# A change to a kernel

A Trainium2 kernel in raw Bass. Each change is traced through the code before it is run; then its result is given, and at the end why.

## The inputs

From the reference program:

~~~python
D_MODEL = 1024
BATCH = 1
SEQ = 512
DEPTH = 1
D_A = 512
HEAD_DIM_A = 128
N_HEADS_A = D_A // HEAD_DIM_A
CHUNK_A = 64
N_HEADS_B = 8
HEAD_DIM_B = 64
D_B = N_HEADS_B * HEAD_DIM_B
IDX_HEADS = 8
IDX_DIM = 64
TOPK_MAX = 256
Q_BLOCK = 128
N_BUCKETS = 32
MAX_DISTANCE = 128
ALPHA = (2 * DEPTH) ** 0.25
BETA = (8 * DEPTH) ** -0.25
LN_EPS = 1e-5
RMS_EPS = 1e-6
SPLITS = [D_A, D_A, D_A, D_A, D_B, D_B, D_B, D_B, IDX_HEADS * IDX_DIM, IDX_DIM, IDX_HEADS, D_MODEL, D_MODEL]
N_IN = sum(SPLITS)
kernel_name = "hgrn2_dsa_gated_hybrid_deepnorm"
_drawn_inputs = setup_inputs
def setup_inputs(seed: int = 0) -> dict:
    key = jax.random.key(seed)
    ks = jax.random.split(key, 12)
    f32 = jnp.float32
    x = jax.random.normal(ks[0], (BATCH, SEQ, D_MODEL), f32)
    w_in = jax.random.normal(ks[1], (DEPTH, D_MODEL, N_IN), f32) * D_MODEL ** -0.5
    b_in = jax.random.normal(ks[2], (DEPTH, N_IN), f32) * 0.02
    w_up_a = jax.random.normal(ks[3], (DEPTH, D_A, D_MODEL), f32) * (D_A ** -0.5) * BETA
    w_up_b = jax.random.normal(ks[4], (DEPTH, D_B, D_MODEL), f32) * (D_B ** -0.5) * BETA
    w_out = jax.random.normal(ks[5], (DEPTH, D_MODEL, D_MODEL), f32) * (D_MODEL ** -0.5) * BETA
    lb_logits = jax.random.normal(ks[6], (DEPTH, D_A), f32) * 0.5
    norm_a_g = 1.0 + 0.02 * jax.random.normal(ks[7], (DEPTH, D_A), f32)
    rel_bias = jax.random.normal(ks[8], (N_BUCKETS, N_HEADS_B), f32) * 0.5
    ln_g = 1.0 + 0.02 * jax.random.normal(ks[9], (DEPTH, D_MODEL), f32)
    ln_b = 0.02 * jax.random.normal(ks[10], (DEPTH, D_MODEL), f32)
    return {"x": x, "w_in": w_in, "b_in": b_in, "w_up_a": w_up_a, "w_up_b": w_up_b, "w_out": w_out,
            "lb_logits": lb_logits, "norm_a_g": norm_a_g, "rel_bias": rel_bias, "ln_g": ln_g, "ln_b": ln_b}
def setup_inputs(seed=0):
    import zlib
    import numpy as np
    out = dict(_drawn_inputs(seed))
    spreads = {}
    factors = {'b_in': 8.0,
     'w_up_b': 2.876,
     'norm_a_g': 8.0,
     'rel_bias': 8.0,
     'ln_g': 2.845,
     'ln_b': 2.92}
    for name, (base, spread) in spreads.items():
        noise = np.random.default_rng([zlib.crc32(name.encode()), seed]).standard_normal(out[name].shape)
        drawn = base * np.exp(spread * noise) if base else spread * noise
        out[name] = __import__('jax').numpy.asarray(drawn.astype(out[name].dtype))
    for name, factor in factors.items():
        out[name] = (out[name] * factor).astype(out[name].dtype)
    return out
~~~

## The kernel

This version passes the check below. Parts that the changes do not touch are left out, as marked.

~~~python
from contextlib import ExitStack
import numpy as np
import concourse.bass as bass
from concourse import mybir
F32 = mybir.dt.float32
F32R = mybir.dt.float32r
I32 = mybir.dt.int32
ALU = mybir.AluOpType
ACT = mybir.ActivationFunctionType
P = 128
D_MODEL, SEQ, DEPTH = 1024, 512, 1
D_A = D_B = 512
HEADS_A, HEADS_B, HEADS_I = 4, 8, 8
TOPK = min(256, SEQ // 4)
BUCKETS, MAX_DISTANCE = 32, 128
ALPHA = (2 * DEPTH) ** 0.25
LN_EPS, RMS_EPS = 1e-5, 1e-6
KT = D_MODEL // P
TB = SEQ // P
UW = 256
QSCALE = 64 ** -0.5
WSCALE = HEADS_I ** -0.5
NEG = -1e30
TAKEN = -3e38
F_FLOOR = -40.0
SEG = 64
NSEG = SEQ // SEG
LEVELS = (64, 32, 16, 8, 4, 2, 1)
UNITS = ["kiwi", "qi0", "qi1", "zb0", "zb1", "za0", "za1", "qb0", "kb0", "vb0", "qb1", "kb1", "vb1",
         "ia0", "ia1", "fa0", "qa0", "fa1", "qa1", "ga0", "ga1", "ga2", "ga3",
         "gb0", "gb1", "up0", "gb2", "up1", "gb3", "up2", "up3"]
NMAIN = len(UNITS)
NOUT = 4
NU = NMAIN + NOUT
COLUMNS = {"qa": 0, "fa": 512, "ia": 1024, "za": 1536, "qb": 2048, "kb": 2560, "vb": 3072, "zb": 3584,
           "qi": 4096, "ki": 4608, "wi": 4672, "ga": 4680, "gb": 5704}
WKI = 64 + HEADS_I
NPROJ = [sum(not n.startswith("up") for n in UNITS[:u]) for u in range(NMAIN + 1)]
DOTS = [(b, h) for b in range(1, TB) for h in range(HEADS_I)]
ITEMS = [(b, 4 * g + h) for g in range(2) for b in range(TB) for h in range(4)]
GROUPS = [(g, b) for g in range(2) for b in range(TB)]
QK0 = len(DOTS)
TREE0 = QK0 + len(ITEMS)
N_CONSTS = 6
T5W = SEQ + P
TREE = [("diag", 0), ("diag", 1), ("lv", 0), ("128", 0), ("256", 0), ("256", 1),
        ("lv", 1), ("lv", 2), ("lv", 3), ("lv", 4), ("lv", 5), ("lv", 6)]
NTREE = len(TREE)
Q_DOTS = 4 * 3
Q_ITEM = [39 + i if i < 16 else 55 + 2 * (i - 16) // 3 for i in range(len(ITEMS))]
Q_GROUP = [Q_ITEM[4 * n + 3] + 3 for n in range(len(GROUPS))]
Q_TREE = (73, 83)
Q_MERGE = 4 * UNITS.index("gb0")
TURNS = sorted([(q + 1, 0, i) for i, q in enumerate(Q_ITEM)] + [(q, 1, n) for n, q in enumerate(Q_GROUP)])
TURNS = [t[1:] for t in TURNS]
ROUNDS = TOPK // 8
def topk_rounds():
    plan = {}
    for b, first, per in ((1, 17, 2), (2, 25, 2), (3, 33, 1.5)):
        for r in range(ROUNDS):
            plan.setdefault(first + int(r / per), []).append((b, r))
    return plan
def lvl_item(pair, lv):
    return TREE0 + NTREE * pair + TREE.index(("lv", lv))
def hybrid_kernel(nc, x_t, x_tok, w_units, w_kiwi, b_cols, b_ia, b_vb, lb_cols, g_cols, rel_bias,
                  ln_g, ln_b, one_hot, ident, causal, tree_masks, out):
    with ExitStack() as ctx:
        def sb(name, shape, dt=F32, stack=ctx):
            return stack.enter_context(nc.sbuf_tensor(name, shape, dt))
        def sem(name):
            return ctx.enter_context(nc.semaphore(name))
        x_hi, x_lo = (sb(n, [P, KT, SEQ], F32R) for n in ("x_hi", "x_lo"))
        w_raw = sb("w_raw", [P, 2, KT * UW])
        w_hi, w_lo = (sb(n, [P, 2, KT, UW], F32R) for n in ("w_hi", "w_lo"))
# ... lines 75 to 78 left out
        bias = sb("bias", [P, 2 * NMAIN])
        bias_q = sb("bias_q", [P, 2 * NMAIN])
        bias_ia, bias_vb = sb("bias_ia", [P, D_A]), sb("bias_vb", [P, D_B])
        w_idx = sb("w_idx", [P, TB, HEADS_I])
        lb = sb("lb", [P, 7, HEADS_A])
        g_a = sb("g_a", [P, HEADS_A])
        eps = sb("eps", [P, 2])
        best8 = sb("best8", [P, 8])
        nmax = sb("nmax", [P, 2])
        prob_sum, prob_rcp = sb("prob_sum", [P, 2, 4]), sb("prob_rcp", [P, 2, 4])
        stats, aggr, rstd = sb("stats", [P, TB, 2, 6]), sb("aggr", [P, TB, 2]), sb("rstd", [P, TB, 2])
        z_a = sb("z_a", [P, HEADS_A, SEQ])
        z_b = sb("z_b", [P, HEADS_B // 2, SEQ])
        U1 = 78 * 1024 + 512
        with ExitStack() as s:
            q_idx = sb("q_idx", [P, 4, SEQ], stack=s)
            k_idx = sb("k_idx", [P, SEQ], stack=s)
            score = {b: sb(f"score{b}", [P, (b + 1) * P], stack=s) for b in range(1, TB)}
            relus = sb("relus", [P, 2, SEQ], stack=s)
            q_b, k_b = sb("q_b", [P, 4, SEQ], stack=s), sb("k_b", [P, 4, SEQ], stack=s)
            v_b = sb("v_b", [P, TB, D_B], stack=s)
            t5 = sb("t5", [P, HEADS_B, SEQ], stack=s)
            pen = {b: sb(f"pen{b}", [P, (b + 1) * P], stack=s) for b in range(1, TB)}
            logit = sb("logit", [P, 2, SEQ], stack=s)
            prob = sb("prob", [P, 2, SEQ], stack=s)
            prob_t = sb("prob_t", [P, 2, SEQ], stack=s)
            o_tok = sb("o_tok", [P, 2, 4 * 64], stack=s)
        with ExitStack() as s:
            cum = sb("cum", [P, HEADS_A, SEQ], stack=s)
# ... lines 108 to 136 left out
            ln_gb = sb("ln_gb", [P, 2, D_MODEL], stack=s)
            x_res = sb("x_res", [P, TB, D_MODEL], stack=s)
        ps = [ctx.enter_context(nc.psum_tensor(f"bank{i}", [P, 512], F32)) for i in range(8)]
        proj_bank, log_bank, turn_bank, out_bank = ps[0:2], ps[2:4], ps[4:6], ps[6:8]
        up_bank = log_bank + turn_bank
        y_bank = [out_bank + proj_bank, log_bank + turn_bank]
        t5_rep = nc.dram_tensor("t5_rep", [P, HEADS_B, T5W], F32).ap()
        x_in = [sem(f"x_in{k}") for k in range(KT)]
        w_in = [[sem(f"w_in{j}_{a}") for a in range(2)] for j in range(2)]
        early_in, k_twice = sem("early_in"), sem("k_twice")
        consts_in, table_in, rep_out, t5_in = sem("consts_in"), sem("table_in"), sem("rep_out"), sem("t5_in")
        ln_in = sem("ln_in")
        res_in = [sem(f"res_in{t}") for t in range(TB)]
        y_out = sem("y_out")
        table_full, table_done = sem("table_full"), sem("table_done")
        pool_set, bias_q_done = sem("pool_set"), sem("bias_q_done")
        lb_step, lb_exp, lb_log, dve_step = (sem(n) for n in ("lb_step", "lb_exp", "lb_log", "dve_step"))
        x_hi_done, x_lo_done = sem("x_hi_done"), sem("x_lo_done")
        hi_done, lo_done = sem("hi_done"), sem("lo_done")
        part_done = sem("part_done")
        proj_out = [sem(f"proj_out{j}") for j in range(2)]
        log_full, log_out = sem("log_full"), [sem(f"log_out{j}") for j in range(2)]
# ... lines 159 to 162 left out
        w_idx_done, relu_used, pen_done, topk_step = sem("w_idx_done"), sem("relu_used"), sem("pen_done"), sem("topk_step")
# ... lines 164 to 176 left out
        def unit_width(u):
            return WKI if u < NMAIN and UNITS[u] == "kiwi" else UW
        def raw(u):
            w = unit_width(u)
            return w_raw[:, u % 2, 0:KT * w].rearrange("p (k n) -> p k n", k=KT)
        def split_target(u, over_x, ring):
            if NMAIN <= u < NMAIN + 2:
                c = (u - NMAIN) * UW
                return over_x[:, :, c:c + UW]
            return ring[:, u % 2, :, 0:unit_width(u)]
        def wait_split_target(eng, u):
            gb3, up2, up3 = (UNITS.index(n) for n in ("gb3", "up2", "up3"))
            last = {NMAIN: gb3, NMAIN + 1: gb3, NMAIN + 2: up2, NMAIN + 3: up3}.get(u, u - 2)
            if last >= 0:
                eng.wait_ge(part_done, 2 * last + (2 if last else 1))
        def wait_proj_out(eng, name, i):
            eng.wait_ge(proj_out[i], NPROJ[UNITS.index(name)] + 1)
        def wait_log_out(eng, idx):
            eng.wait_ge(log_out[idx % 2], idx // 2 + 1)
        def wait_turn_out(eng, idx):
            eng.wait_ge(turn_out[idx % 2], idx // 2 + 1)
        def item_turn(i):
            return TURNS.index((0, i))
        def group_turn(n):
            return TURNS.index((1, n))
        def wait_tree_out(eng, p):
            wait_log_out(eng, TREE0 + NTREE * (p + 1) - 2)
            wait_log_out(eng, TREE0 + NTREE * (p + 1) - 1)
        def wait_lvl_multiplied(eng, p, lv):
            eng.wait_ge(log_full, TREE0 + NTREE * p + TREE.index(("lv", lv)) + 1)
        def items_at(q):
            return [i for i in range(len(ITEMS)) if Q_ITEM[i] == q]
        def groups_at(q):
            return [n for n in range(len(GROUPS)) if Q_GROUP[n] == q]
        def rows(h):
            return slice(64 * (h % 2), 64 * (h % 2) + 64)
        def queries(b):
            return slice(b * P, b * P + P)
        def tree_at(q):
            return [(p, n) for p in range(2) for n in range(NTREE) if Q_TREE[p] + n // 2 == q]
        def flat(ap):
            return ap.rearrange("p a t -> p (a t)")
        def groups(tile, h):
            return tile.rearrange("p (n w) -> p n w", w=2 * h)
        def strided(base, dims):
            return bass.AP(base.tensor, base.offset, [list(base.ap[0])] + dims)
        def att_blocks(a, h=None):
            step = SEQ + P
            if h is None:
                return strided(att[:, a, 0, 0:P], [[step, TB], [1, P]])
            return strided(att[:, a, 0, h:P], [[step, TB], [2 * h, 64 // h], [1, h]])
        def z_part(n):
            return (z_b if n < 4 else z_a)[:, n % 4, :]
        def wait_dist(eng, p, lv):
            if lv % 2:
                eng.wait_ge(dist_dve, 3 * p + lv // 2 + 1)
            else:
                eng.wait_ge(dist_pool, 4 * p + lv // 2 + 1)
        def part_out_at(q):
            u, i = (q // 4 - 1, 1) if q % 4 == 0 else (q // 4, 0)
            if u < 0 or q % 2 or not UNITS[u][2:].isdigit():
                return None
            return UNITS[u][:2], 2 * int(UNITS[u][2]) + i
        def merged_at(q):
            part = part_out_at(q)
            return part[1] if part and part[0] == "up" else None
        def level_distance(engine, p, lv):
            h = LEVELS[lv]
            c = groups(flat(cum[:, 2 * p:2 * p + 2, :]), h)
            return engine.tensor_tensor(groups(dec[:, lv % 2, :], h), c,
                                        c[:, :, h - 1:h].broadcast_to([P, 2 * SEQ // (2 * h), 2 * h]), ALU.subtract)
# ... lines 248 to 281 left out
        def _(pe):
            def split_product(dst, a_hi, a_lo, b_hi, b_lo, first, last):
                nc.tensor.matmul(dst, a_hi, b_hi, start=first, stop=False)
                nc.tensor.matmul(dst, a_hi, b_lo, start=False, stop=False)
                return nc.tensor.matmul(dst, a_lo, b_hi, start=False, stop=last)
            def wait_piece(u, k):
                if k % 2 == 0:
                    pe.wait_ge(lo_done, 4 * u + k // 2 + 1)
                if u == 0:
                    pe.wait_ge(x_lo_done, k + 1)
            def wait_bank(u, i):
                if NPROJ[u]:
                    pe.wait_ge(proj_out[i], NPROJ[u])
            def quarter_f(u, i, j):
                if j == 0:
                    wait_bank(u, i)
                c = slice(i * P, min(i * P + P, unit_width(u)))
                for k in range(4 * j, 4 * j + 4):
                    if i == 0:
                        wait_piece(u, k)
                    mm = split_product(proj_bank[i][0:c.stop - c.start, :], w_hi[:, u % 2, k, c], w_lo[:, u % 2, k, c],
                                       x_hi[:, k, :], x_lo[:, k, :], k == 0, k == KT - 1)
                if j == 1:
                    mm.then_inc(part_done, 1)
            def quarter_t(u, i, j):
                if j == 0:
                    wait_bank(u, i)
                tk = queries(2 * i + j)
                for k in range(KT):
                    if i == 0 and j == 0:
                        wait_piece(u, k)
                    mm = split_product(proj_bank[i][:, j * UW:(j + 1) * UW], x_hi[:, k, tk], x_lo[:, k, tk],
                                       w_hi[:, u % 2, k, :], w_lo[:, u % 2, k, :], k == 0, k == KT - 1)
                if j == 1:
                    mm.then_inc(part_done, 1)
            def turn_wi():
                wait_proj_out(pe, "kiwi", 0)
                pe.wait_ge(early_in, 32)
                for t in range(TB):
                    mm = nc.tensor.transpose(proj_bank[1][:, t * HEADS_I:(t + 1) * HEADS_I], k_idx[64:WKI, queries(t)],
                                             id_sb[64:WKI, 64:WKI])
                mm.then_inc(part_done, 1)
            def quarter_up(u, i, j):
                fill = 2 * (2 * int(UNITS[u][2]) + i) + j
                if fill < 2:
                    wait_log_out(pe, TREE0 + 2 * NTREE - 2 + fill)
                    pe.wait_ge(o_hi_done, 2 * (j + 1))
                    pe.wait_ge(o_lo_done, 2 * (j + 1))
                elif fill < 4:
                    wait_turn_out(pe, len(TURNS) + HEADS_A - 4 + fill)
                else:
                    pe.wait_ge(up_out[fill % 4], fill // 4)
                c = slice(i * P, i * P + P)
                for k in range(4 * j, 4 * j + 4):
                    if i == 0:
                        wait_piece(u, k)
                    mm = split_product(up_bank[fill % 4][:], w_hi[:, u % 2, k, c], w_lo[:, u % 2, k, c],
                                       o_hi[:, k, :], o_lo[:, k, :], k % 4 == 0, k % 4 == 3)
                if j == 1:
                    mm.then_inc(part_done, 1)
            def log_slot(idx):
                if idx >= 2:
                    wait_log_out(pe, idx - 2)
                return log_bank[idx % 2]
            def dots(i):
                b, h = DOTS[i]
                dst = log_slot(i)
                if i == 0:
                    for name in ("qi0", "qi1"):
                        wait_proj_out(pe, name, 0)
                        wait_proj_out(pe, name, 1)
                    pe.wait_ge(k_twice, 1)
                n = (b + 1) * P
                nc.tensor.matmul(dst[:, 0:n], q_idx[rows(h), h // 2, queries(b)], k_idx[rows(h), 0:n],
                                 start=True, stop=True).then_inc(log_full, 1)
            def scores(i):
                b, h = ITEMS[i]
                dst = log_slot(QK0 + i)
                if b == 0 and h % 2 == 0:
                    wait_proj_out(pe, f"qb{h // 4}", h // 2 % 2)
                    wait_proj_out(pe, f"kb{h // 4}", h // 2 % 2)
                n = (b + 1) * P
                nc.tensor.matmul(dst[:, 0:n], q_b[rows(h), h // 2, queries(b)], k_b[rows(h), h // 2, 0:n],
                                 start=True, stop=True).then_inc(log_full, 1)
            def turn_probs(i):
                b, h = ITEMS[i]
                n = item_turn(i)
                pe.wait_ge(exp_done, i + 1)
                if n >= 2:
                    wait_turn_out(pe, n - 2)
                for c in range(b + 1):
                    mm = nc.tensor.transpose(turn_bank[n % 2][:, queries(c)], prob[:, i % 2, queries(c)], id_sb[:])
                mm.then_inc(turn_full, 1)
            def attend(i):
                b, h = ITEMS[i]
                n = i // 4
                wait_turn_out(pe, item_turn(i))
                if b == 0 and h % 4 == 0:
                    wait_proj_out(pe, f"vb{h // 4}", 0)
                    wait_proj_out(pe, f"vb{h // 4}", 1)
                if h % 4 == 0 and n >= 2:
                    pe.wait_ge(out_out[n % 2], n // 2)
                for c in range(b + 1):
                    mm = nc.tensor.matmul(out_bank[n % 2][:, h % 4 * 64:h % 4 * 64 + 64], prob_t[:, i % 2, queries(c)],
                                          v_b[:, c, h * 64:h * 64 + 64], start=(c == 0), stop=(c == b),
                                          skip_group_check=True)
                mm.then_inc(pv_done, 1)
            def turn_group(n):
                m = group_turn(n)
                pe.wait_ge(out_out[n % 2], n // 2 + 1)
                wait_turn_out(pe, m - 2)
                for c in range(2):
                    mm = nc.tensor.transpose(turn_bank[m % 2][:, queries(c)], o_tok[:, n % 2, queries(c)], id_sb[:])
                mm.then_inc(turn_full, 1)
            def tree(p, n):
                kind, m = TREE[n]
# ... lines 398 to 425 left out
                else:
                    pe.wait_ge(far_done, 6 * p + 6)
                    for t in range(2):
                        mm = nc.tensor.matmul(dst[:, t * 256:t * 256 + 256], far[:, 2, m, queries(t)],
                                              far[:, 3, m, :], start=True, stop=True)
                mm.then_inc(log_full, 1)
            def recur(h):
                bank = out_bank[h % 2]
                pe.wait_ge(out_out[h % 2], len(GROUPS) // 2 + h // 2)
                wait_tree_out(pe, h // 2)
                if h == 0:
                    wait_proj_out(pe, "ia1", 0)
                    wait_proj_out(pe, "ia1", 1)
                for s in range(TB):
                    mm = nc.tensor.matmul(bank[:, s * P:SEQ], v_a[:, s, queries(h)], att[:, h % 2, s, s * P:SEQ],
                                          start=(s == 0), stop=(s == TB - 1), skip_group_check=True)
                mm.then_inc(recur_done, 1)
            def mean_square(h):
                i = len(TURNS) + h
                pe.wait_ge(sq_done, h + 1)
                wait_turn_out(pe, i - 2)
                nc.tensor.matmul(turn_bank[i % 2][:], ones_sb[:], square[:, h % 2, :], start=True,
                                 stop=True).then_inc(turn_full, 1)
            def side(q):
                if q == 4:
# ... lines 451 to 462 left out
                for p, n in tree_at(q):
                    tree(p, n)
                for h in range(HEADS_A):
                    if q == Q_TREE[h // 2] + 7:
                        recur(h)
                    if q == Q_TREE[h // 2] + 8:
                        mean_square(h)
            def t5_table():
                pe.wait_ge(table_in, 32)
                for c in range(2):
                    mm = nc.tensor.matmul(turn_bank[c][0:HEADS_B, 0:T5W // 2], rel_sb[:],
                                          hot_sb[:, c * T5W // 2:(c + 1) * T5W // 2], start=True, stop=True)
                mm.then_inc(table_full, 1)
            for u, name in enumerate(UNITS):
                for q in range(4):
                    i, j = q // 2, q % 2
                    if name.startswith("up"):
                        quarter_up(u, i, j)
                    elif name[:2] in ("vb", "ia"):
# ... lines 482 to 488 left out
            for half in range(2):
                pe.wait_ge(lo_done, 4 * (NMAIN + 2 * half + 2))
                for t in range(TB):
                    bank = y_bank[half][t]
                    if half == 0 and t < 2:
                        pe.wait_ge(out_out[t], len(GROUPS) // 2 + 2)
                    elif half == 0:
                        pe.wait_ge(proj_out[t - 2], NPROJ[NMAIN])
                    else:
                        pe.wait_ge(up_out[t], 2 * KT // 4)
                    for k in range(KT):
# ... lines 500 to 504 left out
                        else:
                            mm = split_product(bank[:].rearrange("p (s n) -> p s n", s=2), *m,
                                               w_hi[:, :, k, :], w_lo[:, :, k, :], k == 0, k == KT - 1)
                    mm.then_inc(y_full, 1)
        @block.scalar
        def _(act):
            def round_tiles(u, k):
                nc.scalar.activation(split_target(u, x_hi, w_hi)[:, k, :], raw(u)[:, k, :],
                                     ACT.Copy).then_inc(hi_done, 1)
            def split_hi(u, a):
                if u == 0:
                    act.wait_ge(w_in[0][0], 16)
                else:
                    act.wait_ge(w_in[u % 2][a], 16 * (u // 2 + (a == 0 or u % 2)))
                if a == 0:
                    wait_split_target(act, u)
                round_tiles(u, slice(4 * a, 4 * a + 4))
            def leave_bank(u, i):
                name = UNITS[u]
                kind = name[:2]
                if kind in ("vb", "ia", "up") or (name == "kiwi" and i == 1):
                    return
                act.wait_ge(part_done, 2 * u + i + 1)
                tile = 0 if name == "kiwi" else 2 * int(name[2]) + i
                c = 2 * u + i
                func, b_col, scale = ACT.Identity, bias[:, c:c + 1], 1.0
                if kind == "ki":
                    nc.scalar.activation(k_idx[0:WKI, :], proj_bank[0][0:WKI, :], ACT.Identity,
                                         bias=bias[0:WKI, c:c + 1]).then_inc(proj_out[0], 1)
                    nc.scalar.preload_act_table_set("sigmoid_and_others")
                    return
                elif kind == "qi":
                    dst = q_idx[:, tile, :]
                elif kind == "qb":
                    dst, b_col, scale = q_b[:, tile, :], bias_q[:, c:c + 1], QSCALE
                    act.wait_ge(bias_q_done, 1)
                elif kind == "kb":
                    dst = k_b[:, tile, :]
                elif kind in ("zb", "za"):
                    n = 2 * (u - UNITS.index("zb0")) + i
                    if n == 0:
                        act.wait_ge(x_lo_done, KT)
                    nc.scalar.activation(gate_a[:, n, :], proj_bank[i][:], ACT.Sigmoid, bias=b_col).then_inc(z_sig, 1)
                    return
                elif kind in ("fa", "qa"):
                    dst = (cum if kind == "fa" else q_a)[:, tile, :]
                    if name == "fa0" and i == 0:
                        act.wait_ge(pen_done, TB - 1)
                elif kind == "ga":
                    dst = gate_a[:, tile, :]
                    if tile == 0:
                        wait_proj_out(act, "za1", 0)
                        wait_proj_out(act, "za1", 1)
                else:
                    dst, func = g_b[:, tile % 4, :], ACT.Sigmoid
                    if tile == 0:
                        act.wait_ge(branch_a, HEADS_A)
                    elif tile >= 4:
                        act.wait_ge(mix_done, tile - 3)
                nc.scalar.activation(dst, proj_bank[i][:], func, bias=b_col, scale=scale).then_inc(proj_out[i], 1)
            def relu(i):
                b, h = DOTS[i]
                act.wait_ge(log_full, i + 1)
                if i >= 2:
                    act.wait_ge(relu_used, i - 1)
                n = (b + 1) * P
                nc.scalar.activation(relus[:, i % 2, 0:n], log_bank[i % 2][:, 0:n], ACT.Relu,
                                     scale=QSCALE).then_inc(log_out[i % 2], 1)
            def softmax_exp(i):
                b, h = ITEMS[i]
                wait_log_out(act, QK0 + i)
                if i >= 2:
                    act.wait_ge(turn_full, item_turn(i - 2) + 1)
                if i >= 8:
                    act.wait_ge(rcp_done, i // 4 - 1)
                n = (b + 1) * P
                nc.scalar.activation(prob[:, i % 2, 0:n], logit[:, i % 2, 0:n], ACT.Exp,
                                     bias=nmax[:, i % 2:i % 2 + 1], scale=-1.0,
                                     accum_out=prob_sum[:, i // 4 % 2, h % 4:h % 4 + 1]).then_inc(exp_done, 1)
            def forget(p, n):
# ... lines 585 to 587 left out
                if n == 0:
                    if p == 0:
                        act.wait_ge(lb_step, 4)
                        nc.scalar.activation(lb[:, 6, :], lb[:, 5, :], ACT.Ln, bias=1.0, scale=-1.0).then_inc(lb_log, 1)
                    nc.scalar.activation(dec[:, 0, :], dec[:, 0, :], ACT.Exp).then_inc(f_act, 1)
                elif n == 1:
                    nc.scalar.activation(dec[:, 0, :], dec[:, 0, :], ACT.Ln, bias=1.0).then_inc(f_act, 1)
                elif n == 2:
                    nc.scalar.activation(dec[:, 1, :], dec[:, 1, :], ACT.Exp, scale=-1.0).then_inc(f_act, 1)
# ... lines 597 to 609 left out
            def near_factors(p):
                act.wait_ge(cum_done, 2 * (p + 1))
                cp = cum[:, 2 * p:2 * p + 2, :]
                if p:
                    act.wait_ge(far_f_done, p)
                    wait_lvl_multiplied(act, 0, 0)
                    act.wait_ge(far_done, 6)
                nc.scalar.activation(far_g[:], cp[:, :, SEG - 1::SEG], ACT.Exp).then_inc(seg_decay, 1)
                nc.scalar.activation(q_r[:], cp, ACT.Exp).then_inc(rl_done, 1)
                wait_dist(act, p, 0)
                nc.scalar.activation(flat(k_l[:]), dec[:, 0, :], ACT.Exp).then_inc(rl_done, 1)
            def level_factors(p, lv):
                wait_dist(act, p, lv)
                h = LEVELS[lv]
                v = groups(dec[:, lv % 2, :], h)
                nc.scalar.activation(v[:, :, h:2 * h], v[:, :, h:2 * h], ACT.Exp).then_inc(fac_done, 1)
                nc.scalar.activation(v[:, :, 0:h], v[:, :, 0:h], ACT.Exp, scale=-1.0).then_inc(fac_done, 1)
# ... lines 627 to 644 left out
            def squares(h):
                act.wait_ge(recur_done, h + 1)
                if h >= 2:
                    act.wait_ge(branch_a, h - 1)
                nc.scalar.activation(square[:, h % 2, :], out_bank[h % 2][:], ACT.Square).then_inc(sq_done, 1)
            def inverse_rms(h):
                i = len(TURNS) + h
                act.wait_ge(turn_full, i + 1)
                nc.scalar.activation(square[:, h % 2, :], turn_bank[i % 2][:], ACT.Ln,
                                     bias=eps[:, 0:1]).then_inc(turn_out[i % 2], 1)
                wait_turn_out(act, i)
                nc.scalar.activation(square[:, h % 2, :], square[:, h % 2, :], ACT.Exp,
                                     scale=-0.5).then_inc(rms_done, 1)
            def round_merged(m):
                act.wait_ge(mix_done, m + 1)
                nc.scalar.activation(m_hi[:, m, :], mix[:, m % 2, :], ACT.Copy).then_inc(m_hi_done, 1)
# ... lines 661 to 736 left out
            for t in range(TB):
                act.wait_ge(y_aggr, t + 1)
                nc.scalar.activation(rstd[:, t, 0:1], aggr[:, t, 1:2], ACT.Ln, bias=eps[:, 1:2]).then_inc(ln_log, 1)
                act.wait_ge(ln_log, t + 1)
                nc.scalar.activation(rstd[:, t, 1:2], rstd[:, t, 0:1], ACT.Exp, scale=-0.5).then_inc(ln_rstd, 1)
        @block.vector
        def _(dve):
            steps = [0]
            def link(ins):
                steps[0] += 1
                ins.then_inc(dve_step, 1)
                dve.wait_ge(dve_step, steps[0])
            def split_x(k):
                dve.wait_ge(x_in[k], 16)
                nc.vector.tensor_copy(x_hi[:, k, :], x_raw[:, k, :]).then_inc(x_hi_done, 1)
                dve.wait_ge(x_hi_done, k + 1)
                nc.vector.tensor_tensor(x_lo[:, k, :], x_raw[:, k, :], x_hi[:, k, :].bitcast(F32),
                                        ALU.subtract).then_inc(x_lo_done, 1)
            def lower_bound():
                nc.vector.tensor_tensor(lb[:, 1, :], lb[:, 0, :], lb[:, 0, :], ALU.subtract).then_inc(lb_step, 1)
                dve.wait_ge(lb_exp, 1)
                nc.vector.reciprocal(lb[:, 3, :], lb[:, 2, :]).then_inc(lb_step, 1)
                dve.wait_ge(lb_step, 2)
                nc.vector.tensor_tensor(lb[:, 4, :], lb[:, 2, :], lb[:, 3, :], ALU.mult).then_inc(lb_step, 1)
                dve.wait_ge(lb_step, 3)
                nc.vector.tensor_tensor(lb[:, 5, :], lb[:, 4, :], lb[:, 4, :], ALU.subtract).then_inc(lb_step, 1)
                dve.wait_ge(lb_step, 4)
            def leave_bank(u, i):
                name = UNITS[u]
                kind = name[:2]
                if kind in ("vb", "ia"):
                    n = int(name[2])
                    c = slice(n * UW, n * UW + UW)
                    if kind == "ia":
                        dve.wait_ge(rep_out, 16)
                    dve.wait_ge(part_done, 2 * u + i + 1)
                    row = (bias_vb if kind == "vb" else bias_ia)[:, c].unsqueeze(1).broadcast_to([P, 2, UW])
                    nc.vector.tensor_tensor((v_b if kind == "vb" else v_a)[:, 2 * i:2 * i + 2, c],
                                            proj_bank[i][:].rearrange("p (t n) -> p t n", t=2), row,
                                            ALU.add).then_inc(proj_out[i], 1)
                elif kind in ("zb", "za"):
                    n = 2 * (u - UNITS.index("zb0")) + i
                    dve.wait_ge(z_sig, n + 1)
                    nc.vector.scalar_tensor_tensor(out=z_part(n), in0=proj_bank[i][:],
                                                   scalar=bias[:, 2 * u + i:2 * u + i + 1], in1=gate_a[:, n, :],
                                                   op0=ALU.add, op1=ALU.mult).then_inc(proj_out[i], 1)
                elif name == "kiwi" and i == 1:
                    dve.wait_ge(part_done, 2 * u + 2)
                    nc.vector.tensor_scalar(
                        w_idx[:], proj_bank[1][:, 0:TB * HEADS_I].rearrange("p (t h) -> p t h", t=TB),
                        WSCALE, None, ALU.mult).then_inc(proj_out[1], 1)
                    nc.vector.tensor_copy(k_idx[64:P, :], k_idx[0:64, :]).then_inc(k_twice, 1)
            def add_score(i):
                b, h = DOTS[i]
                wait_log_out(dve, i)
                n = (b + 1) * P
                w = w_idx[:, b, h:h + 1]
                if i == 0:
                    wait_proj_out(dve, "kiwi", 1)
                    dve.wait_ge(consts_in, 16 * N_CONSTS)
                if h == 0:
                    ins = nc.vector.tensor_scalar(score[b][:], relus[:, i % 2, 0:n], w, None, ALU.mult)
                else:
                    dve.wait_ge(relu_used, i)
                    ins = nc.vector.scalar_tensor_tensor(out=score[b][:], in0=relus[:, i % 2, 0:n], scalar=w,
                                                         in1=score[b][:], op0=ALU.mult, op1=ALU.add)
                ins.then_inc(relu_used, 1)
                if h == HEADS_I - 1:
                    dve.wait_ge(relu_used, i + 1)
                    diag = score[b][:, b * P:b * P + P]
                    link(nc.vector.tensor_tensor(diag, diag, causal_sb[:], ALU.add))
            def topk_round(b, r):
                link(nc.vector.max(best8[:], score[b][:]))
                link(nc.vector.match_replace(score[b][:], best8[:], score[b][:], TAKEN))
                if r == ROUNDS - 1:
                    nc.vector.tensor_scalar(pen[b][:], score[b][:], TAKEN, NEG, ALU.not_equal,
                                            ALU.mult).then_inc(pen_done, 1)
            def move_probs(i):
                b, h = ITEMS[i]
                m = item_turn(i)
                dve.wait_ge(turn_full, m + 1)
                if i >= 2:
                    dve.wait_ge(pv_done, i - 1)
                n = (b + 1) * P
                nc.vector.tensor_copy(prob_t[:, i % 2, 0:n], turn_bank[m % 2][:, 0:n]).then_inc(turn_out[m % 2], 1)
            def logits(i):
                b, h = ITEMS[i]
                dve.wait_ge(log_full, QK0 + i + 1)
                dve.wait_ge(logit_pre, i + 1)
                if i >= 2:
                    dve.wait_ge(exp_done, i - 1)
                n = (b + 1) * P
                lg = logit[:, i % 2, 0:n]
                nc.vector.tensor_tensor_reduce(out=lg, in0=log_bank[i % 2][:, 0:n], in1=lg, scale=-1.0, scalar=3e38,
                                               op0=ALU.add, op1=ALU.min,
                                               accum_out=nmax[:, i % 2:i % 2 + 1]).then_inc(log_out[i % 2], 1)
            def divide_group(n):
                dve.wait_ge(exp_done, 4 * n + 4)
                if n >= 2:
                    dve.wait_ge(out_out[n % 2], n // 2)
                    dve.wait_ge(turn_full, group_turn(n - 2) + 1)
                nc.vector.reciprocal(prob_rcp[:, n % 2, :], prob_sum[:, n % 2, :]).then_inc(rcp_done, 1)
                dve.wait_ge(rcp_done, n + 1)
                dve.wait_ge(pv_done, 4 * n + 4)
                nc.vector.tensor_tensor(o_tok[:, n % 2, :].rearrange("p (h d) -> p h d", h=4),
                                        out_bank[n % 2][:, 0:256].rearrange("p (h d) -> p h d", h=4),
                                        prob_rcp[:, n % 2, :].unsqueeze(2).broadcast_to([P, 4, 64]),
                                        ALU.mult).then_inc(out_out[n % 2], 1)
            def gate_group(n):
                g, b = GROUPS[n]
                m = group_turn(n)
                dve.wait_ge(turn_full, m + 1)
                if n == 0:
                    for name in ("zb0", "zb1"):
                        wait_proj_out(dve, name, 0)
                        wait_proj_out(dve, name, 1)
                z = z_b[:, 2 * g:2 * g + 2, queries(b)]
                nc.vector.tensor_tensor(z, turn_bank[m % 2][:, 0:256].rearrange("p (c t) -> p c t", c=2), z,
                                        ALU.mult).then_inc(turn_out[m % 2], 1)
            def forget(p, n):
                f = flat(cum[:, 2 * p:2 * p + 2, :])
# ... lines 858 to 884 left out
            def near_products(p):
                dve.wait_ge(rl_done, 2 * p + 2)
                dve.wait_ge(k_done, 2 * (p + 1))
                nc.vector.tensor_tensor(q_r[:], q_r[:], q_a[:, 2 * p:2 * p + 2, :], ALU.mult).then_inc(near_done, 1)
                nc.vector.tensor_tensor(k_l[:], k_l[:], k_a[:], ALU.mult).then_inc(near_done, 1)
# ... lines 890 to 906 left out
            def distance(p, lv):
                if lv > 1:
                    dve.wait_ge(qk_done, 2 * (6 * p + lv - 2))
                level_distance(nc.vector, p, lv).then_inc(dist_dve, 1)
# ... lines 911 to 948 left out
            def link_level(p, lv):
                wait_log_out(dve, TREE0 + NTREE * p + TREE.index(("lv", lv - 1)))
            def gate_branch_a(h):
                dve.wait_ge(rms_done, h + 1)
                for name in ("za0", "za1"):
                    wait_proj_out(dve, name, 0)
                    wait_proj_out(dve, name, 1)
                root = square[:, h % 2, :]
                nc.vector.tensor_tensor(root, out_bank[h % 2][:], root, ALU.mult).then_inc(out_out[h % 2], 1)
                dve.wait_ge(out_out[h % 2], len(GROUPS) // 2 + h // 2 + 1)
                nc.vector.scalar_tensor_tensor(out=z_a[:, h, :], in0=root, scalar=g_a[:, h:h + 1], in1=z_a[:, h, :],
                                               op0=ALU.mult, op1=ALU.mult).then_inc(branch_a, 1)
            def split_branches(j):
                z = z_a if j < 2 else z_b
                dve.wait_ge(branch_a, HEADS_A)
                dve.wait_ge(o_hi_done, j + 1)
                nc.vector.tensor_tensor(flat(o_lo[:, 2 * j:2 * j + 2, :]), flat(z[:, 2 * j % 4:2 * j % 4 + 2, :]),
                                        flat(o_hi[:, 2 * j:2 * j + 2, :]).bitcast(F32),
                                        ALU.subtract).then_inc(o_lo_done, 1)
# ... lines 968 to 985 left out
            def residual(t, half):
                c = slice(half * 512, half * 512 + 512)
                dve.wait_ge(y_full, TB * half + t + 1)
                dve.wait_ge(res_in[t], 16)
                link(nc.vector.scalar_tensor_tensor(out=y_sb[:, t, c], in0=x_res[:, t, c], scalar=ALPHA,
                                                    in1=y_bank[half][t][:], op0=ALU.mult, op1=ALU.add))
                link(nc.vector.bn_stats(stats[:, t, half, :], y_sb[:, t, c]))
# ... lines 993 to 1077 left out
            def split_lo(u, j):
                pool.wait_ge(hi_done, 2 * u + j // 2 + 1)
                k = slice(2 * j, 2 * j + 2)
                nc.gpsimd.tensor_tensor(split_target(u, x_lo, w_lo)[:, k, :], raw(u)[:, k, :],
                                        split_target(u, x_hi, w_hi)[:, k, :].bitcast(F32),
                                        ALU.subtract).then_inc(lo_done, 1)
            def bias_and_penalty(i):
                b, h = ITEMS[i]
                if i == 0:
                    pool.wait_ge(t5_in, 16)
                    pool.wait_ge(consts_in, 16 * N_CONSTS)
                if h == 0 and b:
                    pool.wait_ge(pen_done, b)
                if i >= 2:
                    pool.wait_ge(exp_done, i - 1)
                n = (b + 1) * P
                nc.gpsimd.tensor_tensor(logit[:, i % 2, 0:n], t5[:, h, SEQ - n:SEQ], pen[b][:] if b else causal_sb[:],
                                        ALU.add).then_inc(logit_pre, 1)
            def make_reset():
                pool.wait_ge(pv_done, len(ITEMS))
                nc.gpsimd.memset(far_f[:], 1.0)
                nc.gpsimd.memset(reset[:], 1.0).then_inc(reset_set, 1)
                pool.wait_ge(reset_set, 1)
                nc.gpsimd.memset(reset[:, 0:SEQ:SEG], 0.0).then_inc(reset_set, 1)
            def end_distance(p):
                pool.wait_ge(cum_done, 2 * (p + 1))
                c = flat(cum[:, 2 * p:2 * p + 2, :]).rearrange("p (s t) -> p s t", t=SEG)
                nc.gpsimd.tensor_tensor(dec[:, 0, :].rearrange("p (s t) -> p s t", t=SEG),
                                        c[:, :, SEG - 1:SEG].broadcast_to([P, 2 * NSEG, SEG]), c,
                                        ALU.subtract).then_inc(dist_pool, 1)
# ... lines 1108 to 1126 left out
            def distance(p, lv):
                if lv == 2:
                    pool.wait_ge(rl_done, 2 * p + 2)
                else:
                    pool.wait_ge(qk_done, 2 * (6 * p + lv - 2))
                level_distance(nc.gpsimd, p, lv).then_inc(dist_pool, 1)
# ... lines 1133 to 1165 left out
def t5_one_hot():
    d = np.arange(SEQ - 1, -1, -1)
    exact = BUCKETS // 2
    large = exact + (np.log(np.maximum(d, 1).astype(np.float32) / np.float32(exact))
                     / np.float32(np.log(MAX_DISTANCE / exact)) * (BUCKETS - exact)).astype(np.int32)
    bucket = np.where(d < exact, d, np.minimum(large, BUCKETS - 1))
    hot = np.zeros((BUCKETS, T5W), np.float32)
    hot[bucket, np.arange(SEQ)] = 1.0
    return hot
def tree_level_masks():
    key, n = np.arange(P)[:, None], np.arange(64)[None, :]
    return np.stack([(key // (2 * h) == n // h) & (key % (2 * h) < h) for h in LEVELS], 1).astype(np.int32)
def kernel(**inputs):
# ... lines 1179 to 1182 left out
    def unit(rows_by_tile):
        return rows_by_tile.reshape(KT, P, -1).transpose(1, 0, 2).reshape(P, -1)
    units, b_cols = [], np.zeros((P, 2 * NMAIN), np.float32)
    for u, name in enumerate(UNITS):
        kind = name[:2]
# ... lines 1188 to 1212 left out
    args = [nc.dram_tensor(f"in_{k}", v.shape, mybir.dt.from_np(v.dtype), kind="ExternalInput").ap()
            for k, v in arrays.items()]
    out = nc.dram_tensor("out_0", (TB, P, D_MODEL), F32, kind="ExternalOutput").ap()
# ... lines 1216 to 1219 left out
~~~

## The check

Each version is built for the chip and then run in the instruction-level simulator with its race detector on. The run must end, and the outputs must be finite and agree with the reference within bounds. A version can fail by a data race, a semaphore race, a deadlock, NaN or inf, wrong values, a read of memory that it has not written, or a refusal by the build. The simulator fills memory that was never written with NaN and refuses most reads of bytes that still belong to an earlier tile.

## Change 1, to the kernel above

~~~diff
--- before.py
+++ after.py
@@ -46,6 +46,7 @@
 TREE = [("diag", 0), ("diag", 1), ("lv", 0), ("128", 0), ("256", 0), ("256", 1),
         ("lv", 1), ("lv", 2), ("lv", 3), ("lv", 4), ("lv", 5), ("lv", 6)]
 NTREE = len(TREE)
+TREE_AT = [0, 0, 1, 1, 2, 2, 3, 3, 4, 4, 5, 5]
 Q_DOTS = 4 * 3
 Q_ITEM = [39 + i if i < 16 else 55 + 2 * (i - 16) // 3 for i in range(len(ITEMS))]
 Q_GROUP = [Q_ITEM[4 * n + 3] + 3 for n in range(len(GROUPS))]
@@ -91,9 +92,11 @@
         z_b = sb("z_b", [P, HEADS_B // 2, SEQ])
         U1 = 78 * 1024 + 512
         with ExitStack() as s:
-            q_idx = sb("q_idx", [P, 4, SEQ], stack=s)
-            k_idx = sb("k_idx", [P, SEQ], stack=s)
+            k_hi2, k_lo2 = sb("k_hi2", [P, SEQ], F32R, s), sb("k_lo2", [P, SEQ], F32R, s)
+            with ExitStack() as s2:
+                q_hl = sb("q_hl", [P, HEADS_I, SEQ], F32R, s2)
             score = {b: sb(f"score{b}", [P, (b + 1) * P], stack=s) for b in range(1, TB)}
+            wi_t = score[TB - 1][64:WKI, :]
             relus = sb("relus", [P, 2, SEQ], stack=s)
             q_b, k_b = sb("q_b", [P, 4, SEQ], stack=s), sb("k_b", [P, 4, SEQ], stack=s)
             v_b = sb("v_b", [P, TB, D_B], stack=s)
@@ -143,7 +146,8 @@
         t5_rep = nc.dram_tensor("t5_rep", [P, HEADS_B, T5W], F32).ap()
         x_in = [sem(f"x_in{k}") for k in range(KT)]
         w_in = [[sem(f"w_in{j}_{a}") for a in range(2)] for j in range(2)]
-        early_in, k_twice = sem("early_in"), sem("k_twice")
+        early_in = sem("early_in")
+        k_hi_done, q_hi_done, wi_done, k_twice = (sem(n) for n in ("k_hi_done", "q_hi_done", "wi_done", "k_twice"))
         consts_in, table_in, rep_out, t5_in = sem("consts_in"), sem("table_in"), sem("rep_out"), sem("t5_in")
         ln_in = sem("ln_in")
         res_in = [sem(f"res_in{t}") for t in range(TB)]
@@ -213,7 +217,7 @@
         def queries(b):
             return slice(b * P, b * P + P)
         def tree_at(q):
-            return [(p, n) for p in range(2) for n in range(NTREE) if Q_TREE[p] + n // 2 == q]
+            return [(p, n) for p in range(2) for n in range(NTREE) if Q_TREE[p] + TREE_AT[n] == q]
         def flat(ap):
             return ap.rearrange("p a t -> p (a t)")
         def groups(tile, h):
@@ -315,10 +319,10 @@
                 if j == 1:
                     mm.then_inc(part_done, 1)
             def turn_wi():
-                wait_proj_out(pe, "kiwi", 0)
+                pe.wait_ge(wi_done, 1)
                 pe.wait_ge(early_in, 32)
                 for t in range(TB):
-                    mm = nc.tensor.transpose(proj_bank[1][:, t * HEADS_I:(t + 1) * HEADS_I], k_idx[64:WKI, queries(t)],
+                    mm = nc.tensor.transpose(proj_bank[1][:, t * HEADS_I:(t + 1) * HEADS_I], wi_t[:, queries(t)],
                                              id_sb[64:WKI, 64:WKI])
                 mm.then_inc(part_done, 1)
             def quarter_up(u, i, j):
@@ -350,10 +354,11 @@
                     for name in ("qi0", "qi1"):
                         wait_proj_out(pe, name, 0)
                         wait_proj_out(pe, name, 1)
-                    pe.wait_ge(k_twice, 1)
+                    pe.wait_ge(k_twice, 2)
                 n = (b + 1) * P
-                nc.tensor.matmul(dst[:, 0:n], q_idx[rows(h), h // 2, queries(b)], k_idx[rows(h), 0:n],
-                                 start=True, stop=True).then_inc(log_full, 1)
+                nc.tensor.matmul(dst[:, 0:n], q_hl[:, h, queries(b)], k_hi2[:, 0:n], start=True, stop=False)
+                nc.tensor.matmul(dst[:, 0:n], q_hl[rows(h), h, queries(b)], k_lo2[rows(h), 0:n],
+                                 start=False, stop=True).then_inc(log_full, 1)
             def scores(i):
                 b, h = ITEMS[i]
                 dst = log_slot(QK0 + i)
@@ -529,12 +534,17 @@
                 c = 2 * u + i
                 func, b_col, scale = ACT.Identity, bias[:, c:c + 1], 1.0
                 if kind == "ki":
-                    nc.scalar.activation(k_idx[0:WKI, :], proj_bank[0][0:WKI, :], ACT.Identity,
-                                         bias=bias[0:WKI, c:c + 1]).then_inc(proj_out[0], 1)
+                    nc.scalar.activation(k_hi2[0:64, :], proj_bank[0][0:64, :], ACT.Identity,
+                                         bias=bias[0:64, c:c + 1]).then_inc(k_hi_done, 1)
+                    nc.scalar.activation(wi_t, proj_bank[0][64:WKI, :], ACT.Identity,
+                                         bias=bias[64:WKI, c:c + 1]).then_inc(wi_done, 1)
                     nc.scalar.preload_act_table_set("sigmoid_and_others")
                     return
                 elif kind == "qi":
-                    dst = q_idx[:, tile, :]
+                    for h in (2 * tile, 2 * tile + 1):
+                        nc.scalar.activation(q_hl[rows(h), h, :], proj_bank[i][rows(h), :], ACT.Identity,
+                                             bias=bias[rows(h), c:c + 1]).then_inc(q_hi_done, 1)
+                    return
                 elif kind == "qb":
                     dst, b_col, scale = q_b[:, tile, :], bias_q[:, c:c + 1], QSCALE
                     act.wait_ge(bias_q_done, 1)
@@ -764,7 +774,20 @@
             def leave_bank(u, i):
                 name = UNITS[u]
                 kind = name[:2]
-                if kind in ("vb", "ia"):
+                if name == "kiwi" and i == 0:
+                    dve.wait_ge(k_hi_done, 1)
+                    nc.vector.scalar_tensor_tensor(out=k_lo2[0:64, :], in0=proj_bank[0][0:64, :],
+                                                   scalar=bias[0:64, 2 * u:2 * u + 1], in1=k_hi2[0:64, :].bitcast(F32),
+                                                   op0=ALU.add, op1=ALU.subtract).then_inc(proj_out[0], 1)
+                elif kind == "qi":
+                    c = 2 * u + i
+                    for h in (4 * int(name[2]) + 2 * i, 4 * int(name[2]) + 2 * i + 1):
+                        dve.wait_ge(q_hi_done, h + 1)
+                        ins = nc.vector.scalar_tensor_tensor(
+                            out=q_hl[rows(h + 1), h, :], in0=proj_bank[i][rows(h), :], scalar=bias[rows(h), c:c + 1],
+                            in1=q_hl[rows(h), h, :].bitcast(F32), op0=ALU.add, op1=ALU.subtract)
+                    ins.then_inc(proj_out[i], 1)
+                elif kind in ("vb", "ia"):
                     n = int(name[2])
                     c = slice(n * UW, n * UW + UW)
                     if kind == "ia":
@@ -785,7 +808,9 @@
                     nc.vector.tensor_scalar(
                         w_idx[:], proj_bank[1][:, 0:TB * HEADS_I].rearrange("p (t h) -> p t h", t=TB),
                         WSCALE, None, ALU.mult).then_inc(proj_out[1], 1)
-                    nc.vector.tensor_copy(k_idx[64:P, :], k_idx[0:64, :]).then_inc(k_twice, 1)
+                    wait_proj_out(dve, "kiwi", 0)
+                    nc.vector.tensor_copy(k_lo2[64:P, :], k_lo2[0:64, :]).then_inc(k_twice, 1)
+                    nc.vector.tensor_copy(k_hi2[64:P, :], k_hi2[0:64, :]).then_inc(k_twice, 1)
             def add_score(i):
                 b, h = DOTS[i]
                 wait_log_out(dve, i)
~~~

### Trace

1. The diff, in order.
- `TREE_AT = [0, 0, 1, 1, ...]` is new, and `tree_at` uses it in place of `n // 2`.
- `q_idx` and `k_idx` go. `k_hi2` and `k_lo2` [P, 512] F32R enter on stack `s`. `q_hl` [P, 8, 512] F32R enters on a nested stack `s2`. `wi_t` names `score[3][64:72, :]`.
- Semaphores `k_hi_done`, `q_hi_done` and `wi_done` are new.
- `turn_wi` waits on `wi_done` and reads `wi_t`.
- `dots` waits `k_twice` >= 2 and issues two matmuls into the log bank.
- ACT `leave_bank` writes `k_hi2`, `wi_t` and the high halves of `q_hl`.
- DVE `leave_bank` writes `k_lo2` and the low halves, and takes over the `proj_out` increments. Two copies then fill rows 64 to 127.

2. `TREE_AT` holds n // 2 for n = 0..11, so each tree item keeps its quarter: `TREE_AT[5]` is 2 and `TREE_AT[11]` is 5. Nothing moves.

3. Layout. The `with ExitStack() as s2` body ends before `score` is allocated, and leaving the context frees the tensor, just as the two printed `s` blocks share one region. Offsets counted from the start of `q_hl`, in bytes per partition:
- `q_hl`: 0..16383, with head h at 2048h.
- `score1`: 0..1023. `score2`: 1024..2559. `score3`: 2560..4607.
- `relus` slot 0: 4608..6655. Slot 1: 6656..8703.
- `q_b`: 8704..16895.

So `q_hl` shares bytes with all the scores, both relu slots and nearly all of `q_b`. The old `q_idx` stood apart from them. Space shrinks, so no capacity sum is needed.

4. Does `wi_t` collide with `q_hl`? Its bytes 2560..4607 lie in heads 1 and 2. ACT writes `q_hl` for qi0 only after `part_done` >= 3. The PE raises `part_done` to 2 with the last transpose in `turn_wi`, and matmuls complete in program order. The last reader of `wi_t` is therefore done before the overwrite, and this overlap is ordered.

5. The kiwi handoff. ACT writes `k_hi2[0:64]` and increments `k_hi_done`. DVE waits for that, writes `k_lo2[0:64]` and increments `proj_out[0]`. ACT also reads bank rows 64:72 under `wi_done`. Could the PE refill bank 0 while that read runs? `turn_wi` has `pe.wait_ge(wi_done, 1)`, ahead of the next unit on the PE queue. ACT on rows 64:72 and DVE on rows 0:64 may overlap in time, but they are in different quadrants, which the Trainium skill's PSUM page says do not collide. The upper copies follow `wait_proj_out(dve, "kiwi", 0)`, and the value 1 comes after `k_lo2[0:64]` lands. `k_hi_done` was already waited on. `dots` needs both copies, `k_twice` 2.

6. The q handoff. For h = 0, ACT writes rows 0:64 and increments `q_hi_done` to 1. DVE waits >= 1 and writes rows 64:128. For h = 1, ACT writes rows 64:128 under count 2 and DVE writes rows 0:64. The last tile has h = 6, 7 with waits 7 and 8. While DVE reads bank rows 0:64, ACT may read rows 64:128, again different quadrants. DVE reads one PSUM tensor and one SBUF tensor, both at the same start partition, so the operands are legal. `proj_out[i]` rises once, on the odd head. That covers the even head too: VectorE is a strict FIFO and its next instruction has its own wait, though neither hides a missing order, since the even head's write precedes on the same in-order engine. Bank reuse is covered for ACT because DVE waited on both ACT counts.

7. The mathematics: K = 128 with `k_hi2` doubled gives q_hi·k_hi + q_lo·k_hi, and the second matmul on `rows(h)` adds q_hi·k_lo. `start=True`, then `start=False, stop=True`, cover the same columns, so accumulation is sound.

8. Now the overlaps of step 3, with DOTS index i = 8(b-1) + h. `relu(0)` writes `relus[:, 0, 0:256]`, bytes 4608..5631. `dots(2)` reads `q_hl[:, 2, 128:256]`, bytes 4608..5119. `log_slot(2)` waits on `log_out[0]` >= 1, which is `relu(0)` itself. The overwrite is thus ordered ahead of the read, and head 2 at b = 1 multiplies relu outputs in place of queries. `relu(1)` does the same to head 3 (bytes 6656..7679 against 6656..7167). If these reads go through, the top-k scores are finite but wrong on every schedule.

9. Is any of this sharing unordered as well? `add_score(16)` (b = 3, h = 0) writes `score3`, bytes 2560..4607, after `wait_log_out(dve, 16)`, hence after `relu(16)` and `dots(16)`. `dots(17)` (b = 3, h = 1) reads `q_hl[:, 1, 384:512]`, bytes 3584..4095. It waits only on `log_out` for item 15. `relu(15)` in turn waits `relu_used` >= 14, reached by `add_score(13)`. `add_score(16)` does not wait for `log_full` 18. Neither side waits for the other, so the PE read and the DVE write of these 512 bytes are unordered.

10. An earlier pair: `dots(16)` reads head 0, elements 384:512, bytes 1536..2047, inside `score2`. It follows `relu(14)`, which needs `relu_used` >= 13, so `add_score(12)`. The `score2` writes of `add_score(13)`, 14 and 15 are free to overlap it. At the start, `add_score(0)` writes bytes 0..1023, and `dots(1)` to `dots(3)` read elsewhere, so no race falls there.

11. Could the left-out part of `side` add an order? It sets the quarter of each dot and might put a projection wait between. b = 1 must be scored for top-k at quarter 17 with dots starting at quarter 12, which suggests about two dots a quarter, so items 16 and 17 probably stand together. The placement itself is not printed.

12. `q_b` over heads 4 to 7: the qb0 writes come at unit 7, probably after the last dot. That rests on the same unseen lines and adds nothing needed.

13. Weighing. Placing `q_hl` under `score` and `relus` ruins the index queries on every schedule. During the run, before outputs are compared, the race detector should meet the PE read of `q_hl` against the DVE write of `score2` or `score3`. The forecast is a data race first.

Verdict before the run: it fails with a data race (chance of passing: 4 in 100).

### Result

The version failed with a data race.

~~~text
PsumBankConflict: PSUM bank conflict (core 0): PE WRITE(bank0) and the earlier Activation READ(bank0) both use PSUM bank 0, partitions 64-95, and nothing orders them: the earlier instruction is Activation instruction #17 and engine PE is only synchronized with Activation instructions through #16.
Prior Instruction I-2974 : ACT Activation out=[dt.float32@score3_set+32768:[[512, 8], [1, 512]]] in=[dt.float32@bank0_set+32768:[[512, 8], [1, 512]], dt.float32@bias_set+3968:[[62, 8], [1, 1]], 1, 0] func=ActivationFunctionType.Identity  update:S[wi_done]++1
Current Instruction I-230 :  PE Matmult wait:S[lo_done]>=5 out=[dt.float32@bank0_set:[[512, 128], [1, 512]]] in=[dt.float32r@x_hi_set:[[4096, 128], [1, 512]], dt.float32r@w_hi_set+2048:[[4096, 128], [1, 128]]] start_tensor_calc=True stop_tensor_calc=False tile_size=(128, 128) tile_position=(0, 0) 
~~~

## Trying a fix

The message pairs ACT #17, the `wi_t` copy reading bank 0 at partition 64, with a PE write waiting for `lo_done` >= 5: `wait_piece(1, 0)`, the first matmul of `qi0`. That quarter waits for `proj_out[0]` >= 1, which DVE now raises after `k_hi_done` alone, so PE knows ACT only through #16. `turn_wi` does wait for `wi_done`, but likely sits under `q == 4`, behind that matmul, against step 5. The moved `proj_out` increment set it off. It must also cover the `wi_t` read; a DVE wait supplies that for every user of the count. The `qi` increments already follow both ACT reads. The overlaps of steps 8 to 10 remain behind it: `q_hl` belongs over `q_b` and `k_b`, with `score` back at its old offset.

~~~diff
--- before.py
+++ after.py
@@ -94,9 +94,10 @@
         with ExitStack() as s:
             k_hi2, k_lo2 = sb("k_hi2", [P, SEQ], F32R, s), sb("k_lo2", [P, SEQ], F32R, s)
-            with ExitStack() as s2:
-                q_hl = sb("q_hl", [P, HEADS_I, SEQ], F32R, s2)
+            idx_pad = sb("idx_pad", [P, 3 * SEQ], stack=s)
             score = {b: sb(f"score{b}", [P, (b + 1) * P], stack=s) for b in range(1, TB)}
             wi_t = score[TB - 1][64:WKI, :]
             relus = sb("relus", [P, 2, SEQ], stack=s)
+            with ExitStack() as s2:
+                q_hl = sb("q_hl", [P, HEADS_I, SEQ], F32R, s2)
             q_b, k_b = sb("q_b", [P, 4, SEQ], stack=s), sb("k_b", [P, 4, SEQ], stack=s)
             v_b = sb("v_b", [P, TB, D_B], stack=s)
@@ -777,4 +778,5 @@
                 if name == "kiwi" and i == 0:
                     dve.wait_ge(k_hi_done, 1)
+                    dve.wait_ge(wi_done, 1)
                     nc.vector.scalar_tensor_tensor(out=k_lo2[0:64, :], in0=proj_bank[0][0:64, :],
                                                    scalar=bias[0:64, 2 * u:2 * u + 1], in1=k_hi2[0:64, :].bitcast(F32),
~~~

`proj_out[0]` now follows both ACT reads, and no wait closes a cycle. The pad of 6144 bytes plus 4096 for the two keys equals the old 10240, so later tiles keep their offsets. `q_hl` fills exactly the 16384 bytes of `q_b` and `k_b`. Their first writes wait for `part_done` of units 7 and 8, which likely follow the last dot on the PE queue. That unseen placement, and the float32r row tiles, are the remaining risks; a pass is the likelier end. Chance of passing: 76 in 100.

The patched version passed the check.

The run confirms that the patched version passes; it was not run on a chip. The `wi_done` wait cures the bank fault, giving up the overlap of the `k_lo2` subtraction with the `wi_t` read. Moving `q_hl` with the 6144-byte `idx_pad` was not tested alone; the pad spends the space that the change had saved. The place of `turn_wi`, and of the last dot before unit 7, were guessed at from left-out lines.

## Why change 1 failed

Before the change, one activation read rows 0:72 of bank 0 and itself raised `proj_out[0]`, which protected the bank.

The deciding rule is on the Trainium skill's PSUM page: TensorE writing while ScalarE reads one bank × quadrant raises `PSUM_COLLISION` and can corrupt the read. A chip is exposed if the two overlap, and also if the write comes first, for the read would then return `qi0` products; that timing was not run.

For the overlaid `q_hl`, the rule is that shared bytes may be rewritten only after their last reader.

The trace in hindsight. The outcome, a data race, was forecast from another fault than the one reported.

Step 5 decided it wrongly: "ahead of the next unit on the PE queue". The message shows unit 1's first product reaching bank 0 with no `wi_done` wait before it. The step rested on the left-out lines of `side` and the loop.

Step 13 is false in what "the race detector should meet": it met PE against ACT on bank 0, before any dot.

The numbers of steps 3 and 8 to 10 recount correctly: `relus` slot 0 starts at 4608, where head 2's queries for b = 1 start. That second fault follows from the code, but no run showed it. The patched version lacks it: `q_b` and `k_b`, 8192 bytes each, now cover `q_hl`'s 16384. Steps 11 and 12 guessed at unseen placement.

To carry over. When one read of a PSUM bank is split into several, check that what the next writer waits for comes after every one of them, and place each such wait on the queue by its call site before counting it as cover.
